# A change to a kernel

A Trainium2 kernel in raw Bass. Each change is traced through the code before it is run; then its result is given, and at the end why.

## The inputs

From the reference program:

~~~python
D_MODEL = 1024
BATCH = 1
SEQ = 256
DEPTH = 1
CHUNK = 64
N_META = 16
HEAD_DIM = 64
Q_BLOCK = 128
POOL_WINDOWS = (2, 4, 8, 16)
N_POOL_GROUPS = 4
POOL_WIDTH = D_MODEL // 4
POOL_GROUP = POOL_WIDTH // N_POOL_GROUPS
FOX_HEADS = (3 * D_MODEL // 8) // HEAD_DIM
FOX_WIDTH = FOX_HEADS * HEAD_DIM
SB_HEADS = (3 * D_MODEL // 8) // HEAD_DIM
SB_WIDTH = SB_HEADS * HEAD_DIM
MIX_WIDTH = POOL_WIDTH + FOX_WIDTH + SB_WIDTH
IN_WIDTH = POOL_WIDTH + 3 * FOX_WIDTH + FOX_HEADS + 3 * SB_WIDTH
IN_SPLITS = (
    POOL_WIDTH,
    POOL_WIDTH + FOX_WIDTH,
    POOL_WIDTH + 2 * FOX_WIDTH,
    POOL_WIDTH + 3 * FOX_WIDTH,
    POOL_WIDTH + 3 * FOX_WIDTH + FOX_HEADS,
    POOL_WIDTH + 3 * FOX_WIDTH + FOX_HEADS + SB_WIDTH,
    POOL_WIDTH + 3 * FOX_WIDTH + FOX_HEADS + 2 * SB_WIDTH,
)
D_FF = ((8 * D_MODEL // 3 + 255) // 256) * 256
EPS = 1e-6
DEPTH_2 = 2
D_FF_2 = 4 * D_MODEL
CONV_CH = D_MODEL // 2
CONV_WIDTH = 31
ATTN_HEAD_DIM = 64
MOBA_BLOCK = 256
def setup_inputs(seed=0):
    out = dict(first_inputs(seed))
    for name, value in second_inputs(seed + 1).items():
        if name != "x":
            out[name + "_2"] = value
    return out
def setup_inputs(seed=0):
    import zlib
    import numpy as np
    out = dict(_drawn_inputs(seed))
    spreads = {}
    factors = {'mix_norm_2': 2.914,
     'ab_ln_g_2': 13.902,
     'ab_ln_b_2': 29.233,
     'c_conv_b_2': 22.279,
     'c_b_r_2': 64.0,
     'c_b_i_2': 28.981,
     'mlp_norm_2': 5.035}
    for name, (base, spread) in spreads.items():
        noise = np.random.default_rng([zlib.crc32(name.encode()), seed]).standard_normal(out[name].shape)
        drawn = base * np.exp(spread * noise) if base else spread * noise
        out[name] = __import__('jax').numpy.asarray(drawn.astype(out[name].dtype))
    for name, factor in factors.items():
        out[name] = (out[name] * factor).astype(out[name].dtype)
    return out
~~~

## The kernel

This version passes the check below. Parts that the changes do not touch are left out, as marked.

~~~python
from contextlib import ExitStack
import concourse.bass as bass
from concourse import mybir
F32 = mybir.dt.float32
F32R = mybir.dt.float32r
ALU = mybir.AluOpType
ACT = mybir.ActivationFunctionType
AX = mybir.AxisListType.X
P = 128
DM = 1024
KC = DM // P
# ... lines 12 to 17 stand in the diff
HD = 64
QSCALE = HD ** -0.5
POOL_W = 256
FOX_W = FOX_HEADS * HD
MOBA_HEADS = 8
CONV_T = 31
CONV_C = 4
SHIFTS = 4
CONV_Q = 8
CONV_X = SEQ + SHIFTS * (CONV_Q - 1)
# ... lines 28 to 31 left out
R = 4
# ... lines 33 to 42 left out
IN3 = MLP2 + 2 * FF2
OUT3 = IN3 + 16
MLP3 = OUT3 + KC
NSLABS = MLP3 + 2 * FF2
EARLY = tuple(n + i for n in (IN1, MLP1, IN2, MLP2, IN3, MLP3) for i in range(2)) + (IN2 - 1, IN3 - 1)
EARLY_LO = tuple(n + i for n in (MLP1, IN2, MLP2, IN3, MLP3) for i in (-1, 0)) + (IN1, IN1 + 1)
QF, KF, VF, PU, QS, KS, VS = 0, 3, 6, 9, 11, 14, 17
def in1_scale(d):
    return QSCALE if QF <= d < KF or QS <= d < KS else 1.0
# ... lines 52 to 56 left out
ROW1_SLOT = 14
# ... lines 58 to 62 left out
GLU_ORDER = (0, 2, 1, 3)
TAPS_COLUMN, TAPS_SLOT = {6: 2, 7: 2, 8: 2, 9: 2, 10: 2}, (3, 3, 3, 3, 3, 2, 2, 2)
IN2_STEP = {1: 9, 2: 13, 3: 17, 4: 10, 6: 14, 7: 18, 8: 11, 10: 15, 11: 19}
# ... lines 66 to 79 stand in the diff
E_IN2 = E_MLP1 + 2 * FF1
E_MLP2 = E_IN2 + 20
E_IN3 = E_MLP2 + FF2
E_MLP3 = E_IN3 + 16
(ACC_OUT1, ACC_MLP1, ACC_OUT2, ACC_MLP2, ACC_OUT3, ACC_MLP3) = range(6)
(A_NORM1, A_MIX1, A_NORM2, A_MIX0, A_CAT2, A_MLP0, A_MIXC, A_LRU, A_MLPC) = range(9)
(F_MIX1, F_CAT2, F_CONV, F_LRU) = range(4)
# ... lines 87 to 90 left out
PAR = (("norm1", KC), ("norm2", KC), ("final_norm", KC), ("mix_norm_2", 2 * KC), ("mlp_norm_2", 2 * KC),
       ("final_norm_2", KC), ("c_conv_b_2", KC), ("c_b_r_2", KC), ("c_b_i_2", KC), ("c_lambda_2", KC),
       ("pool_scale", 2), ("fox_out_gain", 3), ("sb_out_gain", 3), ("ab_ln_g_2", CONV_C), ("ab_ln_b_2", CONV_C),
       ("c_conv_w_2", LRU_T * KC), ("ab_conv_w_2", CONV_T * CONV_C), ("forget", FOX_HEADS * KC))
COL = {name: sum(n for _, n in PAR[:i]) for i, (name, _) in enumerate(PAR)}
PAR_N = sum(n for _, n in PAR)
# ... lines 97 to 103 left out
FOX_S, MOBA_S = FOX_HEADS, MOBA_HEADS
FOX_U, MOBA_U = 2 * FOX_S, 2 * MOBA_S
FL_P = HD + FOX_HEADS
FL_M = 32
FOX_N = (NMETA + P, NMETA + SEQ)
# ... lines 109 to 111 left out
def build(nc, slabs, xT, par_in, fbias_in, poolw_in, gatew_in, convw_in, out):
    with ExitStack() as ctx:
        def sb(name, shape, dt=F32):
            return ctx.enter_context(nc.sbuf_tensor(name, shape, dt))
        def sem(name):
            return ctx.enter_context(nc.semaphore(name))
        bank = [ctx.enter_context(nc.psum_tensor(f"bank{i}", [P, 512], F32)) for i in range(8)]
        gemm_bank = bank[0:2]
        acc_bank = bank[2:6]
        stat_bank = bank[6]
        aux_bank = bank[7]
        def half(b, j):
            return b[:, SEQ * (j % 2):SEQ * (j % 2) + SEQ]
        def slot_bank(u):
            return acc_bank[3] if u % 2 else gemm_bank[0]
        def col_bank(i):
            return aux_bank if i == 2 else gemm_bank[i % 2]
        def in1_bank(i):
            return acc_bank[0] if i == 3 else col_bank(i)
        raw = sb("raw", [P, R, KC, P])
        whi = sb("whi", [P, R, KC, P], F32R)
# ... lines 133 to 140 stand in the diff
        rstd = sb("rstd", [P, T1])
        r1, ln_r = sb("r1", [P, SEQ]), sb("ln_r", [P, SEQ])
        proj = sb("proj", [P, 20, T1])
        hidhi = sb("hidhi", [P, 4, SEQ], F32R)
        hidlo = sb("hidlo", [P, 4, SEQ], F32R)
        tri_r = sb("tri_r", [P, P], F32R)
        ones_r = sb("ones_r", [P, P], F32R)
        par = sb("par", [P, PAR_N + KC])
        fbias = sb("fbias", [FL_P, 1])
# ... lines 150 to 153 left out
        eps = sb("eps", [P, 1])
        eps2 = sb("eps2", [P, 1])
        dist = sb("dist", [P, 2, SEQ])
        cum = sb("cum", [FL_P, T1])
        cumT = sb("cumT", [P, 2 * FOX_HEADS])
        vtok = sb("vtok", [P, 3, 2 * FOX_W])
        ssb = sb("ssb", [P, 2, T1])
# ... lines 161 to 163 left out
        prob = sb("prob", [P, 4, T1])
        hidg = ssb[:, :, 0:SEQ]
        hidu = prob[:, 0:2, 0:SEQ]
# ... lines 167 to 169 left out
        y = sb("y", [P, KC, SEQ])
        hid, hid2 = y[:, 0:2, :], y[:, 2:4, :]
        zpad = sb("zpad", [P, CONV_C, CONV_X + SHIFTS])
        t8 = sb("t8", [P, KC, SEQ])
        cv = t8[:, 0:CONV_C, :]
# ... lines 175 to 201 left out
        hi_done, lo_done, slab_used = sem("hi_done"), sem("lo_done"), sem("slab_used")
# ... lines 203 to 209 left out
        af_ready, ahi_ready, alo_ready = sem("af_ready"), sem("ahi_ready"), sem("alo_ready")
# ... lines 211 to 216 left out
        p_normed, pT, pT_copied, o_ready = sem("p_normed"), sem("pT"), sem("pT_copied"), sem("o_ready")
# ... lines 218 to 225 left out
        hsq, hstat, hstd = sem("hsq"), sem("hstat"), sem("hstd")
        glu, z_pad, convw_loaded = sem("glu"), sem("z_pad"), sem("convw_loaded")
        z_shifted = [sem(f"z_shifted{i}") for i in range(CONV_C)]
# ... lines 229 to 235 stand in the diff
        lru_root, lru_gelu, lru_ix, pad0 = sem("lru_root"), sem("lru_gelu"), sem("lru_ix"), sem("pad0")
        dve_chain, act_chain, pool_chain = sem("dve_chain"), sem("act_chain"), sem("pool_chain")
        scaled, fin_ready, stored = sem("scaled"), sem("fin_ready"), sem("stored")
        gatew = vtok[:, :, :].rearrange("p a b -> p (a b)")[:, 0:2 * DM].rearrange("p (g c t) -> p g c t", g=2, c=KC)
        flat = proj[:, :, :].rearrange("p c t -> p (c t)")
        sb_bank = (aux_bank, gemm_bank[1])
        sum_bank = (aux_bank[:, :].rearrange("p (a b) -> p a b", a=2),
                    gemm_bank[1][:, 0:2 * (SBW - SEQ)].rearrange("p (a b) -> p a b", a=2))
        sbo_bank = (half(gemm_bank[0], 0), half(gemm_bank[0], 1), half(aux_bank, 0))
        sbs_bank = (half(gemm_bank[0], 0), half(gemm_bank[0], 1), half(aux_bank, 1))
        consts_done = 13
        def hid_buf(f, last):
            return 2 if f == last else f % 2
# ... lines 249 to 255 stand in the diff
            sp.dma_start(h[:, 0:2, :], xT[:, 0:2, :]).then_inc(x_loaded[0], 16)
            for i in range(PIECES):
                for b in range(2):
# ... lines 259 to 273 left out
        def _(pool):
# ... lines 275 to 282 left out
            def pair_sums(i, lo=NMETA, n=KC // 2):
                for j in range(n):
                    pool.wait_ge(sq_ready, KC * i + 2 * j + 2)
                    a = sq[:, 2 * j, lo:]
                    pool.tensor_tensor(a, a, sq[:, 2 * j + 1, lo:], ALU.add).then_inc(sum_ready, 1)
# ... lines 288 to 300 left out
            pool.memset(eps[:, :], EPS).then_inc(consts, 1)
# ... lines 302 to 338 left out
            pool.tensor_tensor(win2[:, 1, 15:], win[:, 1, 15:], win[:, 1, 7:T1 - 8], ALU.add).then_inc(pool_d, 1)
# ... lines 340 to 359 left out
            pool.wait_ge(conv, CONV_C - 1)
# ... lines 361 to 370 left out
            pool.wait_ge(o_ready, FOX_S + MOBA_S)
# ... lines 372 to 375 left out
            for j in range(KC):
                pool.wait_ge(lru_gate, 2 * j + 2)
                pool.tensor_tensor(y[:, j, :], y[:, j, :], af[:, j, :], ALU.mult).then_inc(lru_ix, 1)
# ... lines 379 to 381 left out
        def _(act):
# ... lines 383 to 387 left out
            act.dma_start(par[:, 0:PAR_N], par_in).then_inc(par_loaded, 16)
            for c in range(2, KC, 2):
                act.dma_start(h[:, c:c + 2, :], xT[:, c:c + 2, :]).then_inc(x_loaded[c // 2], 16)
            def split(n, q=0):
                act.wait_ge(raw_loaded[n % R], 16 * (n // R + (1 if n % R >= 2 else 0) + q))
                if n >= R:
                    act.wait_ge(slab_used, n + R * q - R + 1)
                act.activation(whi[:, n % R, :, :], raw[:, n % R, :, :], ACT.Copy).then_inc(hi_done, 1)
            def split_ahead(n, q=0):
                if n not in EARLY and n + LOOKAHEAD < NSLABS:
                    split(n + LOOKAHEAD, q)
# ... lines 399 to 403 left out
            def residual_squares(i, j):
                if i == N_MIX0:
                    for k in (j, j + 1):
                        act.activation(sq[:, k, NMETA:], h[:, k, NMETA:], ACT.Square, scale=gg[:, k:k + 1]).then_inc(sq_ready, 1)
                else:
                    act.activation(sq[:, j:j + 2, NMETA:], h[:, j:j + 2, NMETA:], ACT.Square).then_inc(sq_ready, 2)
            def residual_hi(i, lo=NMETA):
                for k in range(KC):
# ... lines 412 to 418 stand in the diff
                        act.activation(sq[:, k, lo:], h[:, k, lo:], ACT.Square).then_inc(sq_ready, 1)
            def squares(lo=NMETA):
                for k in range(0, KC, 2):
                    act.activation(sq[:, k:k + 2, lo:], h[:, k:k + 2, lo:], ACT.Square).then_inc(sq_ready, 2)
# ... lines 423 to 426 left out
            def inverse_root(dst, tmp, src, n, least=eps):
                link(act.activation(tmp, src, ACT.Ln, bias=least[:, 0:1], scale=1.0 / n))
                return act.activation(dst, tmp, ACT.Exp, scale=-0.5)
            def norm_factor(i, src, lo=NMETA):
                act.wait_ge(stat_ready, i + 1)
                inverse_root(rstd[:, lo:], std[:, lo:], src, DM).then_inc(rstd_ready, 1)
            def operand_hi(s, f, k):
                act.wait_ge(af_ready, KC * f + k + 1)
                act.activation(row_operand(s, k)[0], af[:, k, :], ACT.Copy).then_inc(ahi_ready, 1)
            def values(i, dst, bank):
                act.wait_ge(vT, i + 1)
                act.activation(vtok[:, 0:2, dst:dst + P], bank[:, 0:2 * P].rearrange("p (a b) -> p a b", a=2), ACT.Copy)
                act.activation(vtok[0:NMETA, 2, dst:dst + P], bank[0:NMETA, 2 * P:3 * P], ACT.Copy).then_inc(v_ready, 1)
            def probabilities(s, s0, keys):
                for hd in range(2):
# ... lines 442 to 448 left out
                    act.activation(prob[:, 2 * (s % 2) + hd, 0:n], ssb[:, hd, 0:n], ACT.Exp, bias=nmax[:, u:u + 1],
                                   accum_out=rsum[:, u:u + 1]).then_inc(p_ready, 1)
            def transposed(s, s0, copies):
                act.wait_ge(pT, s + 1)
                if s >= 1:
                    act.wait_ge(o_ready, s0 + s)
                copies(s % 2).then_inc(pT_copied, 1)
            def fox_transposed(s, hd):
                full, m = P * (s % 2 + 1), NMETA
                act.wait_ge(fox_T, 2 * s + hd + 1)
                if s >= 1:
                    act.wait_ge(o_ready, s)
                act.activation(probT[:, hd, 0:full], acc_bank[2][:, 0:full], ACT.Copy)
                act.activation(probT[0:m, hd, full:full + P], acc_bank[2][0:m, full:full + P], ACT.Copy).then_inc(fox_T_copied, 1)
            def moba_copies(t):
                full = P * (t + 1)
                return act.activation(probT[:, :, 0:full], stat_bank[:, :].rearrange("p (a b) -> p a b", a=2)[:, :, 0:full],
                                      ACT.Copy)
            exp_ln_tables()
            act.wait_ge(par_loaded, 16)
            for i in range(PIECES):
# ... lines 470 to 476 stand in the diff
                       .then_inc(hi_done if i == PIECES - 1 else piece_hi, 1)
            act.dma_start(fbias[:, :], fbias_in).then_inc(small_loaded, 16)
# ... lines 479 to 483 left out
            norm_factor(N_NORM1, stat_bank[:, 0:T1], 0)
            for n in range(IN1, IN1 + FOX_READY):
                split_ahead(n)
                if n == IN1 + 2:
                    act.wait_ge(fl_x, 1)
                    link(act.activation(lf[:, 1, :], lf[:, 0, :], ACT.Abs))
                    link(act.activation(lf[:, 2, :], lf[:, 1, :], ACT.Exp, scale=-1.0))
                    act.activation(lf[:, 3, :], lf[:, 2, :], ACT.Ln, bias=1.0).then_inc(fl_ln, 1)
                if n == IN1 + 4:
                    act.wait_ge(gprod, 2)
                    link(act.activation(gg[:, :], gg[:, :], ACT.Ln, bias=eps[:, 0:1]))
                    link(act.activation(gg[:, :], gg[:, :], ACT.Exp, scale=0.5))
            act.wait_ge(consts, consts_done)
            act.activation(tri_r[:, :], tri[:, :], ACT.Copy).then_inc(sb_ones, 1)
            act.activation(ones_r[:, :], ones[:, :], ACT.Copy).then_inc(sb_ones, 1)
            values(0, 0, acc_bank[2])
            values(1, P, acc_bank[3])
            for u in range(ROW1_SLOT + KC):
                if u == ROW1_SLOT:
                    act.wait_ge(slab_used, OUT1)
                    operand_hi(A_MIX1, F_MIX1, 0)
# ... lines 505 to 510 left out
                if u in SB_COPY:
                    p = SB_COPY[u]
                    act.wait_ge(sbo_ready, p + 1)
                    act.activation(y[:, 5 + p, :], sbo_bank[p], ACT.Copy).then_inc(sbo_copied, 1)
                    act.wait_ge(sbo_copied, p + 1)
                    act.activation(sq[:, 3 + p, NMETA:], y[:, 5 + p, :], ACT.Square).then_inc(sb_sq, 1)
                if u in FOX_COPY:
                    p = FOX_COPY[u]
                    act.wait_ge(o_ready, 2 * p + 2)
                    act.activation(y[:, 2 + p, :], half(stat_bank, p), ACT.Copy).then_inc(o_copied, 1)
# ... lines 521 to 531 left out
                if u in FOX_STAT:
                    p = FOX_STAT[u]
                    act.wait_ge(hstat, p + 1)
                    inverse_root(sq[:, p, NMETA:], sq[:, p, NMETA:], half(stat_bank, p), HD).then_inc(hstd, 1)
                if u in SB_W:
                    p = SB_W[u]
                    act.wait_ge(r_masked, p + 1)
                    act.activation(sbz[p % 2], sbz[p % 2], ACT.Exp).then_inc(w_ready, 1)
                if u in SB_HI:
# ... lines 541 to 544 left out
                    act.activation(sbhi, sbs, ACT.Copy).then_inc(sb_hi, 1)
                if u in SB_STAT:
                    p = SB_STAT[u]
                    act.wait_ge(sb_stat, p + 1)
                    inverse_root(sq[:, 3 + p, NMETA:], sq[:, 3 + p, NMETA:], sbs_bank[p], HD).then_inc(sb_std, 1)
                if u in SB_LN:
# ... lines 551 to 556 left out
                    act.activation(sbt, sbt, ACT.Ln, bias=1.0).then_inc(z_ln, 1)
# ... lines 558 to 562 left out
            def swiglu(f, n, q=0, row=True):
# ... lines 564 to 569 left out
                act.activation(hidhi[:, hid_buf(f, FF1 - 1), :], hid2[:, f % 2, :], ACT.Copy).then_inc(hid_hi, 1)
                if f < FF1 - 1:
                    split_ahead(n + 1, 3 * q)
                if f >= 1 and row:
                    split_ahead(n + 2, 3 * q)
# ... lines 575 to 583 left out
            split_ahead(IN2 - 2)
# ... lines 585 to 588 left out
            inverse_root(rstd[:, NMETA:], std[:, NMETA:], half(stat_bank, 0), DM, eps2).then_inc(rstd_ready, 1)
            for k in range(0, KC, 2):
                act.activation(t8[:, k:k + 2, :], h[:, k:k + 2, NMETA:], ACT.Square).then_inc(plain_sq, 2)
            for i in range(len(IN2_FIRST)):
                split_ahead(IN2 + i)
# ... lines 594 to 597 left out
            exp_ln_tables()
            act.wait_ge(plain_stat, 1)
            act.wait_ge(rstd_ready, RS0[N_MIX0] + 1)
# ... lines 601 to 615 stand in the diff
                        act.activation(vtok[:, 0:2, P * pair:P * pair + P],
# ... lines 617 to 626 stand in the diff
                    act.activation(cv[:, GLU_ORDER[i], :], half(acc_bank[3], i), ACT.Copy).then_inc(conv, 1)
                if u == LN_MEAN_STEP:
# ... lines 629 to 654 stand in the diff
            def squared_relu(f, n, e0, q=0, row=True):
                split_ahead(n, q)
                act.wait_ge(gemm_evac, e0 + f + 1 + 2 * q)
                if f == 2:
                    act.wait_ge(slab_used, n + 2)
                act.activation(hidhi[:, hid_buf(f, FF2 - 1), :], hid[:, f % 2, :], ACT.Square).then_inc(hid_hi, 1)
                if f >= 2 and row:
                    split_ahead(n + 1, q)
            def squared_relu_mlp(base, e0):
                for f in range(3):
                    squared_relu(f, base + f, e0)
                split_ahead(base + 4)
# ... lines 667 to 672 left out
                split_ahead(base + 2 * FF2 - 2)
            squared_relu_mlp(MLP2, E_MLP2)
            residual_hi(N_MIXC)
            split_early(IN3)
            norm_factor(N_MIXC, stat_bank[:, 0:SEQ])
            def gates(k):
                act.wait_ge(lru_sum, k + 1)
                for g, (dst, name) in enumerate(((sq[:, k, NMETA:], "c_b_r_2"), (y[:, k, :], "c_b_i_2"))):
                    b = COL[name] + k
                    act.activation(dst, half(acc_bank[k % 4], g), ACT.Sigmoid, bias=par[:, b:b + 1]).then_inc(lru_gate, 1)
# ... lines 683 to 685 left out
                act.activation(t8[:, k, :], sq[:, k, NMETA:], ACT.Tanh, scale=lam[:, 0, k:k + 1]).then_inc(lru_tanh, 1)
# ... lines 687 to 689 left out
            for i in range(2 * KC):
                if IN3 + i < OUT3 - 1:
                    split_ahead(IN3 + i)
                if i < KC:
                    w, b = COL["c_conv_w_2"] + KC * (LRU_T - 1) + i, COL["c_conv_b_2"] + i
                    act.wait_ge(gemm_evac, E_IN3 + i + 1)
                    act.activation(af[:, i, :], proj[:, 8 + i, NMETA:], ACT.Identity, scale=par[:, w:w + 1],
                                   bias=par[:, b:b + 1]).then_inc(tap0, 1)
                for k in GATES.get(i, ()):
                    gates(k)
                if i == 10:
                    for j in range(KC):
                        act.activation(proj[:, 8 + j, NMETA:], sq[:, j, NMETA:], ACT.Exp, scale=lam[:, 3, j:j + 1])\
                           .then_inc(lru_exp, 1)
                if i in (11, 12):
                    j = 4 * (i - 11)
                    act.wait_ge(lru_tanh, j + 4)
# ... lines 707 to 720 stand in the diff
                    gelus(6, KC)
            split_ahead(MLP3 - 1)
            exp_ln_tables()
            residual_hi(N_MLPC)
            split_early(MLP3)
            norm_factor(N_MLPC, stat_bank[:, 0:SEQ])
            squared_relu_mlp(MLP3, E_MLP3)
            residual_hi(N_FINAL)
            for k in range(FINAL_D, KC):
                g = GAIN[N_FINAL] + k
                act.activation(af[:, k, :], h[:, k, NMETA:], ACT.Copy, scale=par[:, g:g + 1]).then_inc(scaled, 1)
            norm_factor(N_FINAL, stat_bank[:, 0:SEQ])
        @block.vector
        def _(dve):
# ... lines 735 to 739 left out
            def split(n, q=0):
                dve.wait_ge(hi_done, n + 1 + R * q)
                dve.tensor_tensor(wlo[:, n % R, :, :], raw[:, n % R, :, :], whi[:, n % R, :, :].bitcast(F32),
                                  ALU.subtract).then_inc(lo_done, 1)
            def split_ahead(n, q=0):
                if n not in EARLY_LO and n + LOOKAHEAD < NSLABS:
                    split(n + LOOKAHEAD, q)
# ... lines 747 to 750 left out
            def operand_lo(s, k):
                dve.wait_ge(ahi_ready, KC * s + k + 1)
                hi, lo = row_operand(s, k)
                dve.tensor_tensor(lo, af[:, k, :], hi.bitcast(F32), ALU.subtract).then_inc(alo_ready, 1)
# ... lines 755 to 761 stand in the diff
                    if j < KC - 2:
                        dve.wait_ge(acc_ready, 3 * m + j // 2 + 1)
                    else:
                        dve.wait_ge(slab_used, n + 1)
                    dve.tensor_tensor(h[:, j, NMETA:], half(acc_bank[j // 2], j), h[:, j, NMETA:], ALU.add)\
                       .then_inc(h_ready, 1)
                if s is not None:
                    for j in range(KC):
                        residual_lo(i, s, j)
            def take(n, src, d, scale=1.0, lo=NMETA, ahead=True):
                dve.wait_ge(slab_used, n + 1)
                dve.scalar_tensor_tensor(proj[:, d, lo:], src[:, lo:T1], scale, rstd[:, lo:],
                                         ALU.mult, ALU.mult).then_inc(gemm_evac, 1)
                if ahead:
                    split_ahead(n)
# ... lines 777 to 802 left out
            dve.tensor_tensor(par[:, G_PROD:G_PROD + KC], par[:, g0:g0 + KC], par[:, g1:g1 + KC], ALU.mult).then_inc(gprod, 1)
# ... lines 804 to 806 left out
            dve.tensor_tensor(gg[:, :], par[:, g0:g0 + KC], par[:, g0:g0 + KC], ALU.mult).then_inc(gprod, 1)
# ... lines 808 to 829 left out
            dve.tensor_scalar(fl_part, acc_bank[1][:, 0:T1], 1.0, None, ALU.mult).then_inc(fl_copied, 1)
# ... lines 831 to 835 left out
            for n in range(IN1, IN1 + FOX_READY):
                d = IN1_ORDER[n - IN1]
                take(n, in1_bank(n - IN1), d, in1_scale(d), in1_lo(d))
                if n == IN1:
                    dve.wait_ge(small_loaded, 32)
                    dve.wait_ge(fl_sum, 1)
                    link(dve.tensor_tensor(lf[:, 4, :], acc_bank[2][0:FL_P, 0:T1], rstd[0:FL_P, :], ALU.mult))
# ... lines 843 to 848 left out
            def fox_bias(s, hd, dst):
                t, n = s % 2, FOX_N[s % 2]
                c = FOX_HEADS * t + 2 * (s // 2) + hd
                return dve.scalar_tensor_tensor(dst, acc_bank[hd][:, 0:n], cumT[:, c:c + 1], fmask[:, t, 0:n],
                                                ALU.add, ALU.add)
            dve.wait_ge(cum_t, 1)
            dve.tensor_scalar(cumT[:, :], aux_bank[:, 0:2 * FOX_HEADS], 1.0, None, ALU.mult).then_inc(cum_t, 1)
            dve.wait_ge(cum_t, 2)
            def head_norm(k):
                g = COL["fox_out_gain"] + k
                dve.scalar_tensor_tensor(af[:, 2 + k, :], y[:, 2 + k, :], par[:, g:g + 1], sq[:, k, NMETA:],
# ... lines 860 to 867 stand in the diff
                    head_norm(FOX_NORM[u])
                if u in SB_NORM:
                    dve.wait_ge(sb_std, SB_NORM[u] + 1)
# ... lines 871 to 885 left out
                if u in SB_SUMS:
                    p = SB_SUMS[u]
                    dve.wait_ge(r_ready, p + 1)
                    for a, c0, c1 in ((0, 0, SEQ), (1, SEQ, SBW)):
# ... lines 890 to 898 left out
                if u == 7:
                    dve.wait_ge(pool_mixed, 1)
                    for c in range(2):
                        g = COL["pool_scale"] + c
                        dve.tensor_scalar(af[:, c, :], half(aux_bank, c), par[:, g:g + 1], None, ALU.mult).then_inc(af_ready, 1)
                if 1 <= u < ROW1_SLOT:
                    d = IN1_ORDER[n - IN1]
                    take(n, slot_bank(u), d, in1_scale(d), in1_lo(d), ahead=False)
                if u in SB_HI:
# ... lines 908 to 913 stand in the diff
                    dve.wait_ge(hstd, FOX_NORM[u] + 1)
                    head_norm(FOX_NORM[u])
                if u >= ROW1_SLOT and u + 1 < ROW1_SLOT + KC:
                    operand_lo(A_MIX1, u + 1 - ROW1_SLOT)
# ... lines 918 to 920 left out
            def swiglu(f, n, q=0, row=True):
                dve.wait_ge(slab_used, n + 1 + 12 * q)
                src = aux_bank if f == 1 else gemm_bank[0]
                dve.tensor_tensor(hidg[:, f % 2, :], src[:, NMETA:T1], rstd[:, NMETA:], ALU.mult).then_inc(gemm_evac, 1)
                split_ahead(n, 3 * q)
                dve.wait_ge(slab_used, n + 2 + 12 * q)
                dve.tensor_tensor(hidu[:, f % 2, :], gemm_bank[1][:, NMETA:T1], rstd[:, NMETA:], ALU.mult).then_inc(gemm_evac, 1)
# ... lines 928 to 930 left out
                if f == FF1 - 1:
                    split_ahead(n + 1, 3 * q)
# ... lines 933 to 936 left out
                if f < FF1 - 1:
                    split_ahead(n + 1, 3 * q)
                if f >= 1 and row:
                    split_ahead(n + 2, 3 * q)
# ... lines 941 to 953 left out
            def final_residual(k):
                if k == 0:
                    dve.wait_ge(rstd_ready, RS0[N_MIX0] + 2)
                g = COL["final_norm"] + k
                dve.scalar_tensor_tensor(h[:, k, NMETA:], h[:, k, NMETA:], par[:, g:g + 1], r1[:, :],
                                         ALU.mult, ALU.mult).then_inc(h_final, 1)
            def taps(t0, n):
# ... lines 961 to 963 left out
                for t in range(t0, t0 + n):
                    w = COL["ab_conv_w_2"] + CONV_C * t + k
                    z = zpad[:, k, t:t + SEQ]
                    if t == 0:
                        link(dve.tensor_scalar(cv[:, k, :], z, par[:, w:w + 1], None, ALU.mult))
                    elif t < CONV_T - 1:
                        link(dve.scalar_tensor_tensor(cv[:, k, :], z, par[:, w:w + 1], cv[:, k, :], ALU.mult, ALU.add))
                    else:
                        dve.scalar_tensor_tensor(cv[:, k, :], z, par[:, w:w + 1], cv[:, k, :], ALU.mult, ALU.add)\
# ... lines 973 to 975 left out
            for i, c in enumerate(IN2_FIRST):
                take(IN2 + i, col_bank(i), c, QSCALE if 8 <= c < 12 else 1.0)
                tap = taps(tap, TAPS_COLUMN.get(i, 0))
            def alibi_bias(s, hd, dst):
                t, n = s % 2, MOBA_N[s % 2]
                slope = 2.0 ** (-8.0 * (2 * (s // 2) + hd + 1) / MOBA_HEADS)
                return dve.scalar_tensor_tensor(dst, dist[:, t, 0:n], -slope, gemm_bank[hd][:, 0:n],
                                                ALU.mult, ALU.add)
            n = IN2 + len(IN2_FIRST)
# ... lines 985 to 1015 stand in the diff
                    for k in range(CONV_C):
                        dve.scalar_tensor_tensor(cv[:, k, :], half(acc_bank[3], 0), -1.0 / (CONV_C * P), cv[:, k, :],
# ... lines 1018 to 1023 stand in the diff
            dve.wait_ge(h_final, KC)
            acc_add(ACC_OUT2, MLP2 - 1, N_MLP0, A_MLP0)
            split_early(MLP2)
            dve.wait_ge(rstd_ready, RS0[N_MLP0] + 1)
            def squared_relu(f, n, e0, m0, q=0, row=True):
                dve.wait_ge(slab_used, n + 1 + 4 * q)
                dve.scalar_tensor_tensor(hid[:, f % 2, :], col_bank(f)[:, NMETA:T1], 0.0, rstd[:, NMETA:],
                                         ALU.max, ALU.mult).then_inc(gemm_evac, 1)
                split_ahead(n, q)
# ... lines 1033 to 1039 left out
                if f >= 2 and row:
                    split_ahead(n + 1, q)
            def squared_relu_mlp(base, e0, m0):
                for f in range(3):
                    squared_relu(f, base + f, e0, m0)
                split_ahead(base + 4)
# ... lines 1046 to 1051 left out
                split_ahead(base + 2 * FF2 - 2)
# ... lines 1053 to 1056 left out
            link(dve.tensor_scalar(lam[:, 0, :], par[:, c:c + KC], -1.0, 0.0, ALU.mult, ALU.max))
# ... lines 1058 to 1060 left out
            acc_add(ACC_MLP2, IN3 - 1, N_MIXC, A_MIXC)
            split_early(IN3)
# ... lines 1063 to 1071 left out
                link(dve.tensor_tensor(y[:, j, :], y[:, j, :], sq[:, j, NMETA:], ALU.mult))
                link(dve.tensor_tensor_scan(t8[:, j, :], proj[:, 8 + j, NMETA:], y[:, j, :], 0.0, ALU.mult, ALU.add))
            def gated_output(j):
# ... lines 1075 to 1086 stand in the diff
                if 1 <= i <= KC:
                    k = i - 1
                    dve.wait_ge(tap0, k + 1)
                    for t in range(LRU_T - 1):
                        w = COL["c_conv_w_2"] + KC * t + k
                        x0 = NMETA - LRU_T + 1 + t
                        ins = dve.scalar_tensor_tensor(af[:, k, :], proj[:, 8 + k, x0:x0 + SEQ], par[:, w:w + 1],
                                                       af[:, k, :], ALU.mult, ALU.add)
                        if t < LRU_T - 2:
                            link(ins)
                    ins.then_inc(af_ready, 1)
                if i == 11:
                    decay_steps(range(4, KC))
# ... lines 1100 to 1106 stand in the diff
                split_ahead(OUT3 + j - 2)
            split_ahead(MLP3 - 2)
            split_ahead(MLP3 - 1)
# ... lines 1110 to 1115 left out
            for k in range(FINAL_D):
                g = GAIN[N_FINAL] + k
                ins = dve.tensor_scalar(af[:, k, :], h[:, k, NMETA:], par[:, g:g + 1], None, ALU.mult)
# ... lines 1119 to 1121 left out
            for k in range(0, KC, 2):
                dve.tensor_tensor(y[:, k:k + 2, :], af[:, k:k + 2, :],
                                  rstd[:, NMETA:].rearrange("p (a t) -> p a t", a=1).broadcast_to((P, 2, SEQ)),
                                  ALU.mult).then_inc(fin_ready, 1)
        @block.tensor
        def _(pe):
            def three(dst, n, j, xh, xl, start=False, stop=False):
                hi, lo = whi[:, n % R, j, :], wlo[:, n % R, j, :]
                pe.matmul(dst, hi, xh, start=start, stop=False, skip_group_check=True)
                pe.matmul(dst, hi, xl, start=False, stop=False, skip_group_check=True)
                return pe.matmul(dst, lo, xh, start=False, stop=stop, skip_group_check=True)
            def slab_ready(n, q=0):
                pe.wait_ge(lo_done, n + 1 + R * q)
            def column(n, bank, q=0, lo=NMETA, amid=None):
                slab_ready(n, q)
# ... lines 1137 to 1156 stand in the diff
            def first_columns(n, s):
                slab_ready(n + 1)
                for k in range(KC):
# ... lines 1160 to 1162 left out
            def forget_parts(ks):
                for k in ks:
                    pe.wait_ge(x_loaded[k // 2], 16)
                    c = FL_M * (k % 4)
                    ins = pe.matmul(acc_bank[1][c:c + FL_M, 0:T1], flg[:, k, :], h[:, k, :], start=(k < 4), stop=(k >= 4),
# ... lines 1168 to 1184 left out
            def row(n, xh, xl, q=0, first=False, last=False):
# ... lines 1186 to 1190 left out
                ins.then_inc(slab_used, 1)
# ... lines 1192 to 1197 left out
            def last_rows(f, n, m):
                pe.wait_ge(hid_lo, m + 2)
                slab_ready(n + 1)
                for j in range(KC):
                    dst = half(acc_bank[j // 2], j)
# ... lines 1203 to 1206 left out
                ins.then_inc(slab_used, 2)
            def stats(i, lo=NMETA):
                dst = half(stat_bank, 0) if lo else stat_bank[:, 0:T1]
# ... lines 1210 to 1227 left out
            def plain_stats():
                pe.wait_ge(plain_sum, 1)
                pe.matmul(half(stat_bank, 1), ones[:, :], t8[:, 0, :], start=True, stop=True).then_inc(plain_stat, 1)
            def values(c, bank):
                for j, m in enumerate(FOX_TILES[1]):
                    ins = pe.transpose(bank[0:m, P * j:P * j + P], proj[:, c, P * j:P * j + m], ident[:, :])
                ins.then_inc(vT, 1)
            def pair_scores(s, s0, qc, kc, k0, keys, banks, extra=None):
                pair, t = s // 2, s % 2
# ... lines 1237 to 1255 left out
            def pair_values(s, tiles, bank):
                pair, t = s // 2, s % 2
# ... lines 1258 to 1262 left out
                ins.then_inc(o_ready, 1)
# ... lines 1264 to 1272 left out
            for n in range(IN1 + 2, IN1 + FOX_READY):
# ... lines 1274 to 1276 left out
                if n == IN1 + 2:
                    pe.wait_ge(fl_ones, 1)
                    pe.wait_ge(fl_copied, 1)
                    pe.matmul(acc_bank[2][0:FL_P, 0:T1], fl_sel, fl_part, start=True, stop=True).then_inc(fl_sum, 1)
# ... lines 1281 to 1301 left out
            def fox_values(s):
                pair = s // 2
                pe.wait_ge(fox_T_copied, 2 * s + 2)
                if s % 2 == 0:
                    pe.wait_ge(v_ready, pair + 1)
                    if pair >= 1:
                        pe.wait_ge(o_copied, pair)
                elif pair >= 1:
                    pe.wait_ge(hstd, pair)
                pair_values(s, FOX_TILES, half(stat_bank, pair))
            def sb_scores(p):
                if p == 0:
                    pe.wait_ge(af_ready, KC * F_MIX1 + 2)
# ... lines 1315 to 1354 left out
            for u in range(ROW1_SLOT + KC):
# ... lines 1356 to 1392 left out
                if u in FOX_STAT:
                    p = FOX_STAT[u]
                    pe.wait_ge(hsq, p + 1)
                    pe.matmul(half(stat_bank, p), block64[:, :], sq[:, p, NMETA:], start=True, stop=True).then_inc(hstat, 1)
# ... lines 1397 to 1450 left out
            def moba_bank(pair):
                pe.wait_ge(v_ready, 7 + pair)
                if pair >= 1:
                    pe.wait_ge(af_ready, KC * F_CAT2 + pair)
            def conv_half(i, part):
                k = GLU_ORDER[i]
                if part == 0:
                    pe.wait_ge(convw_loaded, 16 * CONV_C)
# ... lines 1459 to 1468 left out
            for u in range(MOBA_U + 3):
# ... lines 1470 to 1497 left out
                if u in OUT2_STEP:
                    if OUT2_STEP[u] == 0:
                        pe.wait_ge(v_ready, 10)
                        pe.wait_ge(ln_std, 1)
# ... lines 1502 to 1505 left out
                if u == LN_MEAN_STEP:
                    pe.wait_ge(ln_sum, 1)
                    pe.matmul(half(acc_bank[3], 0), ones[:, :], sq[:, 4, NMETA:], start=True, stop=True).then_inc(ln_mean, 1)
                if u == LN_VAR_STEP:
                    pe.wait_ge(ln_sum, 2)
                    pe.matmul(half(acc_bank[3], 1), ones[:, :], sq[:, 6, NMETA:], start=True, stop=True).then_inc(ln_var, 1)
# ... lines 1512 to 1535 left out
            for i in range(2, 2 * KC):
# ... lines 1537 to 1539 left out
                for k in GATES.get(i, ()):
                    if k == 0:
                        pe.wait_ge(gatew_loaded, 32)
                    pe.wait_ge(af_ready, KC * F_CONV + k + 1)
# ... lines 1544 to 1611 left out
~~~

## The check

Each version is built for the chip and then run in the instruction-level simulator with its race detector on. The run must end, and the outputs must be finite and agree with the reference within bounds. A version can fail by a data race, a semaphore race, a deadlock, NaN or inf, wrong values, a read of memory that it has not written, or a refusal by the build. The simulator fills memory that was never written with NaN and refuses most reads of bytes that still belong to an earlier tile.

## Change 1, to the kernel above

~~~diff
--- before.py
+++ after.py
@@ -12,6 +12,7 @@
 SEQ = 256
 NMETA = 16
 T1 = NMETA + SEQ
+STRIDE_A, PAD_A = 320, 32
 EPS = 1e-6
 BIG = 1.0e30
 FOX_HEADS = SB_HEADS = 6
@@ -66,14 +67,16 @@
 OUT2 = IN2 + 20
 PAIR_CHUNK = (0, 1, 2, 7)
 CONV_CHUNK = 3
-CAT2_STEP = {12: 0, 13: 1, 15: 2, 16: 3, 17: 4}
+CAT2_STEP = {12: 0, 13: 1, 15: 2, 16: 3, 17: 4, 18: 5}
 OUT2_STEP = {13: 0, 14: 1, 16: 2, 17: 3, 18: 4}
 OUT2_ORDER = (4, 5, 6, 0, 1, 2, 3, 7)
-LN_MEAN_STEP, LN_VAR_STEP, LN_NORM_STEP, SILU_STEP = 9, 11, 13, 15
+PAIR_STEP = {6: 0, 10: 1, 14: 2}
+LN_MEAN_STEP, LN_VAR_STEP, LN_NORM_STEP, SILU_STEP = 9, 11, 13, {15: (0, 1), 17: (2, 3)}
 PLAIN_COLUMN = 4
-FINAL_RESIDUAL, RESIDUAL_ROW = {11: (0, 1)}, {5: (2, 3), 6: (4, 5), 7: (6, 7)}
+RESIDUAL_ROW = {5: (0, 1, 2), 6: (3, 4, 5), 7: (6, 7)}
+DVE_SPLITS = {13: (-1,), 14: (0,), 15: (1,), 16: (2,), 17: (3,), 18: (4,)}
 SQUARES_ROWS, SQUARES_CHUNKS = {1: (0,), 3: (2,), 7: (4, 6)}, {1: (0,), 3: (2,), 5: (4,), 7: (6,)}
-GATES = {3: (0,), 4: (1, 2)} | {k + 2: (k,) for k in range(3, KC)}
+GATES = {k + 3: (k,) for k in range(6)} | {9: (6, 7)}
 IN3_ORDER = tuple(range(8, 16)) + tuple(range(8))
 E_IN1 = 0
 E_MLP1 = E_IN1 + 20
@@ -133,8 +136,9 @@
         wlo = sb("wlo", [P, R, KC, P], F32R)
         h = sb("h", [P, KC, T1])
         af = sb("af", [P, KC, SEQ])
-        ahi = sb("ahi", [P, KC, T1], F32R)
-        alo = sb("alo", [P, KC, T1], F32R)
+        sb("pad_a", [P, PAD_A])
+        ahi = sb("ahi", [P, KC, STRIDE_A], F32R)
+        alo = sb("alo", [P, KC, STRIDE_A], F32R)
         sq = sb("sq", [P, KC, T1])
         gg, half_gb = sb("gg", [P, KC]), sb("half_gb", [P, 2 * CONV_C])
         std = sb("std", [P, T1])
@@ -229,7 +233,7 @@
         conv_summed, conv, conv_taps = sem("conv_summed"), sem("conv"), sem("conv_taps")
         ln_sum, ln_half = sem("ln_sum"), sem("ln_half")
         ln_mean, ln_dev, ln_sq, ln_var = sem("ln_mean"), sem("ln_dev"), sem("ln_sq"), sem("ln_var")
-        ln_std, ln_norm = sem("ln_std"), sem("ln_norm")
+        ln_log, ln_std, ln_norm = sem("ln_log"), sem("ln_std"), sem("ln_norm")
         gatew_loaded = sem("gatew_loaded")
         lam_ln, lam_ready, tap0 = sem("lam_ln"), sem("lam_ready"), sem("tap0")
         lru_sum, lru_gate, lru_exp, lru_tanh, lru_y = sem("lru_sum"), sem("lru_gate"), sem("lru_exp"), sem("lru_tanh"), sem("lru_y")
@@ -249,7 +253,7 @@
         def row_operand(s, k):
             if s == A_LRU and k < 2:
                 return hidhi[:, k, :], hidlo[:, k, :]
-            return ahi[:, k, NMETA:], alo[:, k, NMETA:]
+            return ahi[:, k, NMETA:T1], alo[:, k, NMETA:T1]
         block = ctx.enter_context(nc.Block())
         @block.sync
         def _(sp):
@@ -412,7 +416,7 @@
                     act.wait_ge(h_ready, KC * (i - 1) + k + 1)
                     if i < N_FINAL:
                         g = GAIN[i] + k
-                        act.activation(ahi[:, k, lo:], h[:, k, lo:], ACT.Copy, scale=par[:, g:g + 1]).then_inc(ahi_ready, 1)
+                        act.activation(ahi[:, k, lo:T1], h[:, k, lo:], ACT.Copy, scale=par[:, g:g + 1]).then_inc(ahi_ready, 1)
                         for j in (SQUARES_CHUNKS if i in (N_MIX0, N_MIXC) else SQUARES_ROWS).get(k, ()):
                             residual_squares(i, j)
                     else:
@@ -470,7 +474,7 @@
                 act.wait_ge(x_loaded[i], 16)
                 for k in (2 * i, 2 * i + 1):
                     g = GAIN[N_NORM1] + k
-                    act.activation(ahi[:, k, :], h[:, k, :], ACT.Copy, scale=par[:, g:g + 1]).then_inc(ahi_ready, 1)
+                    act.activation(ahi[:, k, 0:T1], h[:, k, :], ACT.Copy, scale=par[:, g:g + 1]).then_inc(ahi_ready, 1)
                 for b in range(2):
                     act.wait_ge(piece_loaded[b][i], 16)
                     act.activation(whi[:, b, 2 * i:2 * i + 2, :], raw[:, b, 2 * i:2 * i + 2, :], ACT.Copy)\
@@ -601,15 +605,20 @@
             inverse_root(r1[:, :], std[:, NMETA:], half(stat_bank, 1), DM).then_inc(rstd_ready, 1)
             n = IN2 + len(IN2_FIRST)
             for u in range(MOBA_U + 3):
-                if u in IN2_STEP or u in OUT2_STEP:
+                slab = u in IN2_STEP or u in OUT2_STEP
+                if slab and u % 2 and u < max(IN2_STEP) + 1:
                     split_ahead(n)
                     n += 1
-                if u == max(IN2_STEP) + 1:
-                    act.wait_ge(slab_used, OUT2)
-                    operand_hi(A_CAT2, F_CAT2, CAT2_STEP[u])
                 if u % 2 == 0:
                     if 1 <= u // 2 <= MOBA_S:
                         transposed(u // 2 - 1, FOX_S, moba_copies)
+                    if u == LN_VAR_STEP + 1:
+                        act.wait_ge(ln_log, 1)
+                        act.activation(ln_r[:, :], std[:, NMETA:], ACT.Exp, scale=-0.5).then_inc(ln_std, 1)
+                    if u in PAIR_STEP:
+                        pair = PAIR_STEP[u]
+                        act.wait_ge(o_ready, FOX_S + 2 * pair + 2)
+                        act.activation(af[:, PAIR_CHUNK[pair], :], aux_bank[:, 0:SEQ], ACT.Copy).then_inc(af_ready, 1)
                     if u % 4 == 0 and u < MOBA_U:
                         pair = u // 4
                         act.wait_ge(vT, 7 + pair)
@@ -617,10 +626,11 @@
                                        acc_bank[2][:, 0:2 * P].rearrange("p (g d) -> p g d", g=2), ACT.Copy).then_inc(v_ready, 1)
                     if u // 2 < MOBA_S:
                         probabilities(u // 2, FOX_S, MOBA_N)
-                if u >= 6 and u % 4 == 2:
-                    pair = u // 4 - 1
-                    act.wait_ge(o_ready, FOX_S + 2 * pair + 2)
-                    act.activation(af[:, PAIR_CHUNK[pair], :], aux_bank[:, 0:SEQ], ACT.Copy).then_inc(af_ready, 1)
+                if u in CAT2_STEP and u > max(IN2_STEP) + 1:
+                    operand_hi(A_CAT2, F_CAT2, CAT2_STEP[u])
+                if slab and (u % 2 == 0 or u > max(IN2_STEP)):
+                    split_ahead(n)
+                    n += 1
                 if u in (1, 3, 5):
                     i = u // 2 + 1
                     act.wait_ge(conv_summed, i)
@@ -629,26 +639,34 @@
                     for k in range(CONV_C):
                         act.wait_ge(ln_dev, k + 1)
                         act.activation(sq[:, k, NMETA:], cv[:, k, :], ACT.Square).then_inc(ln_sq, 1)
+                if u == max(IN2_STEP):
+                    act.wait_ge(slab_used, OUT2)
+                    operand_hi(A_CAT2, F_CAT2, 0)
                 if u == LN_VAR_STEP:
                     act.wait_ge(ln_var, 1)
-                    inverse_root(ln_r[:, :], std[:, NMETA:], half(acc_bank[3], 1), CONV_C * P).then_inc(ln_std, 1)
+                    act.activation(std[:, NMETA:], half(acc_bank[3], 1), ACT.Ln, bias=eps[:, 0:1], scale=1.0 / (CONV_C * P))\
+                       .then_inc(ln_log, 1)
                 if u == LN_NORM_STEP:
                     exp_tanh_tables()
-                    for k in range(CONV_C):
+                if u in SILU_STEP:
+                    for k in SILU_STEP[u]:
                         act.wait_ge(ln_norm, k + 1)
                         act.activation(sq[:, k, NMETA:], cv[:, k, :], ACT.Tanh, scale=half_gb[:, k:k + 1],
                                        bias=half_gb[:, CONV_C + k:CONV_C + k + 1])
                         act.activation(af[:, CONV_CHUNK + k, :], cv[:, k, :], ACT.Identity, scale=half_gb[:, k:k + 1],
                                        bias=half_gb[:, CONV_C + k:CONV_C + k + 1]).then_inc(ln_half, 1)
-                if u in CAT2_STEP and u > max(IN2_STEP) + 1:
-                    operand_hi(A_CAT2, F_CAT2, CAT2_STEP[u])
             for i in range(max(CAT2_STEP.values()) + 1, KC):
+                if i == KC - 1:
+                    act.wait_ge(o_ready, FOX_S + MOBA_S)
+                    act.activation(af[:, PAIR_CHUNK[3], :], aux_bank[:, 0:SEQ], ACT.Copy).then_inc(af_ready, 1)
                 operand_hi(A_CAT2, F_CAT2, i)
-                split_ahead(OUT2 + i)
+            split_ahead(OUT2 + KC - 3)
+            split_ahead(OUT2 + KC - 2)
             exp_ln_tables()
             link(act.activation(lam[:, 0, :], par[:, COL["c_lambda_2"]:COL["c_lambda_2"] + KC], ACT.Abs))
             link(act.activation(lam[:, 1, :], lam[:, 0, :], ACT.Exp, scale=-1.0))
             act.activation(lam[:, 2, :], lam[:, 1, :], ACT.Ln, bias=1.0).then_inc(lam_ln, 1)
+            split_ahead(OUT2 + KC - 1)
             residual_hi(N_MLP0)
             split_early(MLP2)
             norm_factor(N_MLP0, stat_bank[:, 0:SEQ])
@@ -707,14 +725,14 @@
                     act.wait_ge(lru_exp, j + 4)
                     act.activation(sq[:, j:j + 4, NMETA:], t8[:, j:j + 4, :], ACT.Sqrt, scale=-1.0)\
                        .then_inc(lru_root, 4)
-                if i == 14:
-                    operand_hi(A_LRU, F_LRU, 0)
                 if i in (13, 14):
                     gelus(3 * (i - 13), 3 * (i - 12))
+                if i in (13, 14):
+                    operand_hi(A_LRU, F_LRU, i - 13)
             for j in range(KC):
                 if j == 2:
                     act.wait_ge(slab_used, OUT3)
-                if j >= 1:
+                if j >= 2:
                     operand_hi(A_LRU, F_LRU, j)
                 split_ahead(OUT3 + j - 1)
                 if j == 1:
@@ -755,7 +773,7 @@
             def residual_lo(i, s, k, lo=NMETA):
                 g = GAIN[i] + k
                 dve.wait_ge(ahi_ready, KC * s + k + 1)
-                dve.scalar_tensor_tensor(alo[:, k, lo:], h[:, k, lo:], par[:, g:g + 1], ahi[:, k, lo:].bitcast(F32),
+                dve.scalar_tensor_tensor(alo[:, k, lo:T1], h[:, k, lo:], par[:, g:g + 1], ahi[:, k, lo:T1].bitcast(F32),
                                          ALU.mult, ALU.subtract).then_inc(alo_ready, 1)
             def acc_add(m, n, i, s):
                 for j in range(KC):
@@ -860,8 +878,6 @@
                                          ALU.mult, ALU.mult).then_inc(af_ready, 1)
             for u in range(ROW1_SLOT + KC):
                 n = IN1 + FOX_READY + u - 1
-                if u == ROW1_SLOT:
-                    operand_lo(A_MIX1, 0)
                 softmax_slot(u, FOX_S, 0, FOX_N, fox_bias)
                 if u in FOX_NORM and u > ROW1_SLOT:
                     dve.wait_ge(hstd, FOX_NORM[u] + 1)
@@ -908,6 +924,8 @@
                     p = SB_HI[u]
                     dve.wait_ge(sb_hi, p + 1)
                     dve.tensor_tensor(sblo, sbs, sbhi.bitcast(F32), ALU.subtract).then_inc(sb_lo, 1)
+                if u == ROW1_SLOT - 1:
+                    operand_lo(A_MIX1, 0)
                 if u >= 1:
                     split_ahead(n)
                 if u in FOX_NORM and u < ROW1_SLOT:
@@ -985,31 +1003,34 @@
             for u in range(MOBA_U + 3):
                 if u == max(IN2_STEP) + 1:
                     operand_lo(A_CAT2, CAT2_STEP[u])
-                    split_ahead(OUT2 - 1)
                 softmax_slot(u, MOBA_S, FOX_S, MOBA_N, alibi_bias)
-                if u == LN_NORM_STEP:
+                if u in CAT2_STEP and u > max(IN2_STEP) + 1:
+                    operand_lo(A_CAT2, CAT2_STEP[u])
+                if u == LN_NORM_STEP - 1:
                     dve.wait_ge(ln_std, 1)
                     for k in range(CONV_C):
                         dve.tensor_tensor(cv[:, k, :], cv[:, k, :], ln_r[:, :], ALU.mult).then_inc(ln_norm, 1)
                 if u in IN2_STEP:
                     c = IN2_STEP[u]
-                    take(n, acc_bank[n % 2], c, QSCALE if 8 <= c < 12 else 1.0, ahead=n < OUT2 - 1)
+                    take(n, acc_bank[n % 2], c, QSCALE if 8 <= c < 12 else 1.0, ahead=u < 8)
                     n += 1
+                    if u > 8 and n < OUT2:
+                        split_ahead(n - 1)
+                if u == 9:
+                    split_ahead(n - 1)
                 if u in OUT2_STEP:
-                    split_ahead(n)
                     n += 1
-                if u in CAT2_STEP and u > max(IN2_STEP) + 1:
-                    operand_lo(A_CAT2, CAT2_STEP[u])
+                if u >= max(IN2_STEP) + 2:
+                    for m in DVE_SPLITS.get(u, ()):
+                        split_ahead(OUT2 + m)
                 if u < len(TAPS_SLOT):
                     tap = taps(tap, TAPS_SLOT[u])
-                if u == SILU_STEP:
+                if u in SILU_STEP:
                     dve.wait_ge(af_ready, KC * F_CAT2 + 3)
-                    for k in range(CONV_C):
+                    for k in SILU_STEP[u]:
                         dve.wait_ge(ln_half, k + 1)
                         c = af[:, CONV_CHUNK + k, :]
                         dve.scalar_tensor_tensor(c, sq[:, k, NMETA:], 1.0, c, ALU.add, ALU.mult).then_inc(af_ready, 1)
-                for k in FINAL_RESIDUAL.get(u, ()):
-                    final_residual(k)
                 if u == LN_MEAN_STEP:
                     dve.wait_ge(ln_mean, 1)
                     dve.wait_ge(conv_taps, 1)
@@ -1018,6 +1039,7 @@
                                                  ALU.mult, ALU.add).then_inc(ln_dev, 1)
             for i in range(max(CAT2_STEP.values()) + 1, KC):
                 operand_lo(A_CAT2, i)
+            for i in range(max(CAT2_STEP.values()) + 1, KC):
                 split_ahead(OUT2 + i)
                 for k in RESIDUAL_ROW[i]:
                     final_residual(k)
@@ -1075,12 +1097,15 @@
                 dve.wait_ge(lru_gelu, j + 1)
                 dve.tensor_tensor(af[:, j, :], t8[:, j, :], proj[:, j, NMETA:], ALU.mult).then_inc(af_ready, 1)
             for i, c in enumerate(IN3_ORDER):
-                if i >= 14:
-                    gated_output(i - 14)
+                if i == 14:
+                    gated_output(1)
                 take(IN3 + i, col_bank(i), c, ahead=IN3 + i < OUT3 - 1 and i not in (10, 14))
                 if i == 14:
+                    operand_lo(A_LRU, 1)
+                    split_ahead(IN3 + i)
+                if i == 13:
+                    gated_output(0)
                     operand_lo(A_LRU, 0)
-                    split_ahead(IN3 + i)
                 if i == 10:
                     decay_steps(range(4))
                     split_ahead(IN3 + i)
@@ -1100,7 +1125,8 @@
                 if i in (12, 13):
                     recur(i - 12)
             for j in range(1, KC):
-                operand_lo(A_LRU, j)
+                if j >= 2:
+                    operand_lo(A_LRU, j)
                 if j + 1 < KC:
                     recur(j + 1)
                     gated_output(j + 1)
@@ -1137,20 +1163,20 @@
                 for k in range(KC):
                     if amid and k == 3:
                         amid()
-                    ins = three(bank[:, lo:T1], n, k, ahi[:, k, lo:], alo[:, k, lo:], k == 0, k == KC - 1)
+                    ins = three(bank[:, lo:T1], n, k, ahi[:, k, lo:T1], alo[:, k, lo:T1], k == 0, k == KC - 1)
                 ins.then_inc(slab_used, 1)
             def first_high(n, s, k, lo=NMETA):
                 pe.wait_ge(ahi_ready, KC * s + k + 1)
                 for b in range(2):
                     dst, slot = gemm_bank[b][:, lo:T1], (n + b) % R
                     for w in (whi, wlo):
-                        pe.matmul(dst, w[:, slot, k, :], ahi[:, k, lo:], start=(k == 0 and w is whi), stop=False,
+                        pe.matmul(dst, w[:, slot, k, :], ahi[:, k, lo:T1], start=(k == 0 and w is whi), stop=False,
                                   skip_group_check=True)
             def first_low(n, s, k, lo=NMETA):
                 pe.wait_ge(alo_ready, KC * s + k + 1)
                 for b in range(2):
                     dst, slot = gemm_bank[b][:, lo:T1], (n + b) % R
-                    ins = pe.matmul(dst, whi[:, slot, k, :], alo[:, k, lo:], start=False, stop=(k == KC - 1),
+                    ins = pe.matmul(dst, whi[:, slot, k, :], alo[:, k, lo:T1], start=False, stop=(k == KC - 1),
                                     skip_group_check=True)
                     if k == KC - 1:
                         ins.then_inc(slab_used, 1)
~~~

### Trace

1. Hunks in order.
   - Constants: `STRIDE_A, PAD_A`; `CAT2_STEP` gains `18: 5`; new `PAIR_STEP` and `DVE_SPLITS`; `SILU_STEP` becomes a dict; `FINAL_RESIDUAL` goes and `RESIDUAL_ROW` is rewritten; `GATES` is shifted.
   - SBUF: `pad_a` is added, and rows of `ahi`/`alo` go from 272 to 320 columns.
   - Semaphore: `ln_log` is added.
   - `row_operand` and the ACT, DVE and PE uses of `ahi`/`alo` are cut at `T1`.
   - ACT MOBA loop: `split_ahead`, pair copies (`aux_bank` to `af`), `operand_hi`, LN root and SiLU halves move; the tail after the loop is rewritten.
   - ACT third block: `operand_hi(A_LRU, ...)` for 0 and 1 at i = 13, 14.
   - DVE: `operand_lo(A_MIX1, 0)` moves to the end of u = 13; MOBA loop splits, norms and SiLU move; the tail becomes two loops; `A_LRU` steps move.
   - PE: slices only.

2. Widened operands. Rows are now 320 words, and every changed access ends at `T1` = 272. Writers `ahi[:, k, lo:T1]` and `alo[:, k, lo:T1]` cover what PE reads in `ahi[:, k, lo:T1]`. Columns 272 to 319 are unwritten and no changed line reads them. Growth is 2·8·48·4 + 128 = 3200 bytes per partition; the total cannot be formed from the printed lines.

3. ACT splits in the MOBA loop. `MOBA_U + 3` = 19, so u runs 0 to 18. `IN2_STEP` keys are 1, 2, 3, 4, 6, 7, 8, 10, 11; `OUT2_STEP` keys are 13, 14, 16, 17, 18. The early branch (odd u < 12) fires at 1, 3, 7, 11. The late branch fires at 2, 4, 6, 8, 10, 13, 14, 16, 17, 18. That is 14 calls, n = IN2+11 to OUT2+4, each once. The tail adds `OUT2 + KC - 3`, `- 2`, `- 1`, which are OUT2+5, +6, +7. The high splits are complete.

4. Are the pair copies reachable at the top of u? At u = 6 `transposed(2, ...)` already waits `o_ready` ≥ FOX_S+2, the value the pair 0 copy needs. At u = 10 and 14 the values are again equal (4 and 6). Pair 3 is copied at i = 7. No new cycle.

5. `af_ready` order across ACT and DVE: pairs 0, 1, 2 give +1 to +3. DVE at u = 15 waits `KC * F_CAT2 + 3`, then does k = 0, 1 (+4, +5); u = 17 gives +6, +7. ACT `operand_hi` 3 at u = 16 needs +4, index 4 at u = 17 needs +5, index 5 at u = 18 needs +6, index 6 needs +7. Pair 3 follows index 6 on ACT, so its +8 comes after +7. At u = 17 ACT's `operand_hi` 4 precedes the SiLU of k = 2, 3, and needs only k = 1 from u = 15. The order holds.

6. LN: `ln_log` is incremented by the Ln at u = 11; the Exp at u = 12 waits `ln_log` 1, then gives `ln_std`. DVE waits `ln_std` at u = 12, after `softmax_slot`. ACT's Exp follows `transposed(5, ...)`; the PE side of that transpose is left out. No printed line makes it depend on DVE work after `ln_std`.

7. FOX loop: DVE `operand_lo(A_MIX1, 0)` now sits at u = 13, while ACT's `operand_hi` is at the top of u = 14 after `slab_used` ≥ OUT1. DVE's take at u = 13 precedes it in program order. Whether ACT needs anything DVE does later in u = 13 depends on the left-out slot tables, so this stays open.

8. DVE low splits in the MOBA loop. `ahead=u < 8` covers u = 1, 2, 3, 4, 6, 7: IN2+11 to IN2+16. u = 8 takes IN2+17 without a split; u = 9 calls `split_ahead(n - 1)`, IN2+17. u = 10 takes IN2+18, then n = IN2+19 < OUT2, so IN2+18 is split. u = 11 takes IN2+19 and n = OUT2, so no split. `DVE_SPLITS` at u = 13 to 18 gives OUT2-1, OUT2+0, +1, +2, +3, +4. Next is OUT2+5.

9. Who splits OUT2+5? The tail is `for i in range(max(CAT2_STEP.values()) + 1, KC)`. With `18: 5` the maximum is 5, so the range is 6, 7. Its `split_ahead(OUT2 + i)` covers OUT2+6 and OUT2+7 only. OUT2+5 is called nowhere in the changed DVE code. `lo_done` therefore falls one behind the slab numbering, which PE reads as `lo_done` ≥ n + 1.

10. The same range drives `for k in RESIDUAL_ROW[i]: final_residual(k)`. The dict is `{5: (0, 1, 2), 6: (3, 4, 5), 7: (6, 7)}`. Trip i = 6 does 3, 4, 5; trip i = 7 does 6, 7. Key 5 is never looked up. Before, the maximum was 4, so the range was 5 to 7 doing chunks 2 to 7, and `FINAL_RESIDUAL` at u = 11 did 0 and 1: eight in all. That loop is removed.

11. Consequence: each `final_residual` increments `h_final` once, giving 5. The next line after the tail is `dve.wait_ge(h_final, KC)`, needing 8. Could another caller supply three? The former printed calls already made exactly 8, one per chunk; an unseen ninth would rescale a chunk of `h` twice. So the count stops at 5. DVE waits on itself, and its later `acc_add(ACC_OUT2, ...)` never issues `h_ready`, so ACT's `residual_hi(N_MLP0)` waits too.

12. Does something else fail sooner? The `rstd_ready` wait in `final_residual` sits under `k == 0`, which is skipped, so chunks 3 to 7 read `r1` without it. ACT wrote `r1` before the MOBA loop; DVE has since waited on later ACT increments such as `ahi_ready`. The Trainium skill gives ACT a strict FIFO queue, so the read is most likely ordered. The missing low split can leave PE with a stale `wlo` slot; that corrupts values, but no output is completed once DVE stops.

13. Remaining places: `GATES` still lists 0 to 7 once each (3 to 8, then `9: (6, 7)`). `gated_output(0)` at i = 13 follows `recur(0)` at i = 12, and `gated_output(1)` at i = 14 follows `recur(1)` at i = 13. These lie behind the hang.

14. Weighing: the stalled `h_final` wait is certain on every schedule that reaches it; the missing low split is a second fault of the same cause, and steps 7 and 12 are only possible. The forecast is a hang with DVE at `h_final` 5 of 8.

Verdict before the run: it deadlocks (chance of passing: 3 in 100).

### Result

The version deadlocked.

~~~text
DeadlockException: Deadlock detected!
simulate(): machine quiescent with 22 timeline(s) still parked — deadlock:
  core 0 I-1220: parked on SemWait { wait: SyncWait { sync_type: semaphore, id: 128, ant_name: Some("h_ready"), wait_mode: sem_ge_imm, wait_value: Some(17), wait_reg: None }, receive_overhead_ns: 8 }
  core 0 I-2561: parked on SemWait { wait: SyncWait { sync_type: semaphore, id: 129, ant_name: Some("h_final"), wait_mode: sem_ge_imm, wait_value: Some(8), wait_reg: None }, receive_overhead_ns: 11 }
  core 0 I-332: parked on SemWait { wait: SyncWait { sync_type: semaphore, id: 130, ant_name: Some("sq_ready"), wait_mode: sem_ge_imm, wait_value: Some(26), wait_reg: None }, receive_overhead_ns: 35 }
[cut]
~~~

## Trying a fix

Steps 9 to 11 found this: `h_final` ≥ 8 on I-2561 is DVE's own wait after five increments. `h_ready` ≥ 17 and `sq_ready` ≥ 26 are the downstream waits. The message is cut. The second tail loop must start at 5, restoring chunks 0 to 2 and split OUT2+5.

~~~diff
--- before.py
+++ after.py
@@ -1040,5 +1040,5 @@
             for i in range(max(CAT2_STEP.values()) + 1, KC):
                 operand_lo(A_CAT2, i)
-            for i in range(max(CAT2_STEP.values()) + 1, KC):
+            for i in range(max(CAT2_STEP.values()), KC):
                 split_ahead(OUT2 + i)
                 for k in RESIDUAL_ROW[i]:
~~~

Trips 5, 6 and 7 give all eight `final_residual` calls and the low splits OUT2+5 to OUT2+7, matching ACT's calls, while `operand_lo` keeps 6 and 7 once each. Both low operands precede the splits, so PE rows can free slots without a cycle. Chunk 0 again waits on `rstd_ready`. The risk is a fault behind the old hang, in the left-out PE tail or in the moved `A_LRU` steps, whose printed order looks sound. Chance of passing: 85 in 100.

The patched version passed the check.

The run confirms that eight `h_final` increments and the OUT2+5 call suffice; the patched version was not run on a chip. The patch cures the fault and gives up no part of the change. The forecast's "low splits OUT2+5 to OUT2+7" is too wide: `EARLY_LO` holds MLP2-1, likely OUT2+7 by a left-out line, so that call splits nothing. `min(RESIDUAL_ROW)` as the loop's start would tie it to its keys.

## Why change 1 failed

The rule comes from the code: a wait for `KC` needs eight increments, and `then_inc(h_final, 1)` in `final_residual` gives one per call. Before the change a maximum of 4 started the tail at 5, and `FINAL_RESIDUAL` supplied chunks 0 and 1. By the code a chip would hang too, since nothing else is shown raising `h_final`; not run there.

The trace in hindsight. The forecast was right, and steps 9 to 11 decided it. Step 1 has a loose word: at u = 13 `split_ahead(n)` still follows `operand_lo(A_MIX1, 0)`, so that call is not at the end of the slot. Step 7 rested on left-out slot tables; the patched version keeps that placement and passes, so the simulator settles the doubt there. Steps 3, 8 and 9 name splits by the argument of `split_ahead`; each call that splits anything splits slab `n + LOOKAHEAD`, so step 8's "IN2+18 is split" is false as written, while the count of calls holds. As to step 12's "most likely ordered": in the patched version `final_residual(0)` runs first and its `rstd_ready` wait covers `r1`. Its stale `wlo` effect was not seen apart from the hang, and the one-line patch restores the missing call together with the residuals, so no run tests either alone. Steps 4 to 6 and 13 fit the pass.

To carry over. When a change adds an entry to a step table whose maximum also sets the start of a tail loop, list the trips of every loop using that maximum, and recount the increments that a later wait needs.
